# A change to a kernel

A Trainium2 kernel in raw Bass. Each change is traced through the code before it is run; then its result is given, and at the end why.

## The inputs

From the reference program:

~~~python
D_MODEL = 1024
BATCH = 1
SEQ = 1024
DEPTH = 1
D_MIX = D_MODEL
D_CONV = D_MIX // 2
N_CONV_HEADS = 8
CONV_WIDTH = 31
D_POOL = D_MIX - D_CONV
POOL_WINDOWS = (2, 4, 8, 16)
N_POOL_GROUPS = len(POOL_WINDOWS)
POOL_GROUP_DIM = D_POOL // N_POOL_GROUPS
D_IN = 2 * D_CONV + D_POOL
D_FF = 2816
FFN_CONV_WIDTH = 3
EPS = 1e-6
kernel_name = "hybrid_conformer_pool_convffn_block"
_drawn_inputs = setup_inputs
def setup_inputs(seed: int = 0) -> dict:
    key = jax.random.key(seed)
    ks = jax.random.split(key, 17)
    f32 = jnp.float32
    L = DEPTH
    def nrm(k, shape, scale):
        return jax.random.normal(k, shape, f32) * scale
    return {
        "x": jax.random.normal(ks[0], (BATCH, SEQ, D_MODEL), f32),
        "norm_mix_g": 1.0 + nrm(ks[1], (L, D_MODEL), 0.05),
        "w_in": nrm(ks[2], (L, D_MODEL, D_IN), D_MODEL ** -0.5),
        "conv_a_w": nrm(ks[3], (L, CONV_WIDTH, D_CONV), CONV_WIDTH ** -0.5),
        "conv_a_b": nrm(ks[4], (L, D_CONV), 0.02),
        "ln_a_g": 1.0 + nrm(ks[5], (L, D_CONV), 0.05),
        "ln_a_b": nrm(ks[6], (L, D_CONV), 0.02),
        "pool_w": nrm(ks[7], (L, N_POOL_GROUPS, POOL_GROUP_DIM, POOL_GROUP_DIM), POOL_GROUP_DIM ** -0.5),
        "pool_scale": 1.0 + nrm(ks[8], (L, D_POOL), 0.1),
        "w_out": nrm(ks[9], (L, D_MIX, D_MODEL), D_MIX ** -0.5),
        "norm_ffn_g": 1.0 + nrm(ks[10], (L, D_MODEL), 0.05),
        "w_up": nrm(ks[11], (L, D_MODEL, 2 * D_FF), D_MODEL ** -0.5),
        "conv_f_w": nrm(ks[12], (L, FFN_CONV_WIDTH, D_FF), FFN_CONV_WIDTH ** -0.5),
        "conv_f_b": nrm(ks[13], (L, D_FF), 0.02),
        "w_down": nrm(ks[14], (L, D_FF, D_MODEL), D_FF ** -0.5),
        "norm_final_g": 1.0 + nrm(ks[15], (D_MODEL,), 0.05),
    }
def setup_inputs(seed=0):
    import zlib
    import numpy as np
    out = dict(_drawn_inputs(seed))
    spreads = {}
    factors = {'conv_a_b': 3.925, 'ln_a_b': 7.258, 'conv_f_b': 6.64}
    for name, (base, spread) in spreads.items():
        noise = np.random.default_rng([zlib.crc32(name.encode()), seed]).standard_normal(out[name].shape)
        drawn = base * np.exp(spread * noise) if base else spread * noise
        out[name] = __import__('jax').numpy.asarray(drawn.astype(out[name].dtype))
    for name, factor in factors.items():
        out[name] = (out[name] * factor).astype(out[name].dtype)
    return out
~~~

## The kernel

This version passes the check below. Parts that the changes do not touch are left out, as marked.

~~~python
from contextlib import ExitStack
import concourse.bass as bass
from concourse import mybir
P = 128
BANK = 512
F32 = mybir.dt.float32
F32R = mybir.dt.float32r
ALU = mybir.AluOpType
ACT = mybir.ActivationFunctionType
def hybrid_block(nc, x, norm_mix_g, w_in, conv_a_w, conv_a_b, ln_a_g, ln_a_b, pool_w, pool_scale,
                 w_out, norm_ffn_g, w_up, conv_f_w, conv_f_b, w_down, norm_final_g, out):
    _, SEQ, D = x.shape
    DEPTH, TAPS, D_CONV = conv_a_w.shape
    GROUPS, GDIM = pool_w.shape[1:3]
    D_FF = w_down.shape[1]
    FTAPS = conv_f_w.shape[1]
    WINDOWS = (2, 4, 8, 16)
    EPS = 1e-6
    KT = D // P
    TT = SEQ // P
    HALF = SEQ // 2
    HT = TT // 2
# ... lines 23 to 26 left out
    assert DEPTH == 1 and SEQ == D == 2 * BANK and GDIM == P and GROUPS == CT == 4
# ... lines 28 to 112 left out
    def down_slot(m):
        return (m + 3) % 4
# ... lines 115 to 124 left out
    with ExitStack() as ctx:
        def sb(name, shape, dt=F32):
            return ctx.enter_context(nc.sbuf_tensor(name, shape, dt))
        def sem(name):
            return ctx.enter_context(nc.semaphore(name))
        ROWS = TAPS + 4
        BIAS, LN_G, LN_B, SCALE = range(TAPS, ROWS)
# ... lines 132 to 142 left out
        with ExitStack() as mixer:
            def early(name, shape, dt=F32):
                return mixer.enter_context(nc.sbuf_tensor(name, shape, dt))
            w_hi, w_lo = [], []
            for b in range(2):
                w_hi.append(early(f"w_hi{b}", [P, 2 * D], F32R))
                w_lo.append(early(f"w_lo{b}", [P, 2 * D], F32R))
# ... lines 150 to 152 left out
            gain = early("gain", [P, D])
            prod = early("prod", [P, RING, HALF])
            conv = early("conv", [P, 2, CT, HALF])
            w_hi.append(early("w_hi2", [P, 2 * D], F32R))
            w_lo.append(early("w_lo2", [P, 2 * D], F32R))
            tokens = shared("tokens", [P, GROUPS, SEQ], F32)
            w_hi.append(early("w_hi3", [P, 2 * D], F32R))
            w_lo.append(early("w_lo3", [P, 2 * D], F32R))
# ... lines 161 to 169 left out
        with nc.sbuf_tensor("last_hi", [P, SEQ], F32R) as last_hi:
            with nc.sbuf_tensor("unused", [P, SEQ], F32):
                with nc.sbuf_tensor("junk", [P, 2, SEQ], F32) as junk:
                    final_gain = shared("final_gain", [P, D], F32)
# ... lines 174 to 185 left out
        raw = sb("raw", [P, 2, 2 * D])
        x_sb = sb("x_sb", [P, TT, D])
# ... lines 188 to 197 left out
        IN, FFN, FINAL, LN = range(4)
        sumsq = sb("sumsq", [P, 3, TT])
        std = sb("std", [P, 4, TT])
        rstd = sb("rstd", [P, 4, TT])
# ... lines 202 to 215 left out
        def gate_raw(f):
            return raw[:, 1, 0:SEQ] if f == 1 else raw[:, 0, 0:SEQ]
        def value_raw(f):
            return raw[:, 1, SEQ:2 * SEQ] if f == 1 else raw[:, 0, SEQ:2 * SEQ]
        def factor_raw(f, k):
            low, high = slice(0, HALF), slice(HALF, SEQ)
# ... lines 222 to 224 left out
        def down_raw(q):
            return raw[:, 1, q * HALF:(q + 1) * HALF]
# ... lines 227 to 249 left out
        def part_operand(k):
            low, high = slice(0, HALF), slice(HALF, SEQ)
# ... lines 252 to 257 left out
        slot = [ctx.enter_context(nc.psum_tensor(f"slot{s}", [P, 2 * BANK], F32)) for s in range(4)]
        def slot_of(n):
            return slot[SLOT[n]]
# ... lines 261 to 268 left out
        stored = [sem(f"stored{b}") for b in range(4)]
# ... lines 270 to 277 left out
        squares_done = sem("squares_done")
        std_done = sem("std_done")
        rstd_done = sem("rstd_done")
# ... lines 281 to 315 left out
        x2_done = sem("x2_done")
# ... lines 317 to 319 left out
        value1_loaded = [sem(f"value1_loaded{a}") for a in range(2)]
        down_loaded = [sem(f"down_loaded{kk}") for kk in range(2)]
        part_factor = sem("part_factor")
        part_added = sem("part_added")
        a11_hi_done = sem("a11_hi_done")
        a11_ready = sem("a11_ready")
        odd_hi_done = sem("odd_hi_done")
        odd_ready = sem("odd_ready")
        d1_sum = sem("d1_sum")
        d2_sum = sem("d2_sum")
        d12_hi_done = sem("d12_hi_done")
        d12_ready = sem("d12_ready")
        d3_sum = sem("d3_sum")
        d3_hi_done = sem("d3_hi_done")
        d3_ready = sem("d3_ready")
        d4_sum = sem("d4_sum")
        d4_hi_done = sem("d4_hi_done")
        d4_ready = sem("d4_ready")
        final_gain_loaded = sem("final_gain_loaded")
        block_hi = sem("block_hi")
        block_lo = sem("block_lo")
        first_lo = sem("first_lo")
        factor_done = sem("factor_done")
        p1_copied = sem("p1_copied")
        sum_step = sem("sum_step")
        a22_copied = sem("a22_copied")
        a22_hi_done = sem("a22_hi_done")
        a22_ready = sem("a22_ready")
        s1_sum = sem("s1_sum")
        s1_hi_done = sem("s1_hi_done")
        s1_ready = sem("s1_ready")
        s2_sum = sem("s2_sum")
        s2_hi_done = sem("s2_hi_done")
        s2_ready = sem("s2_ready")
        s3_part = sem("s3_part")
        s3_sum = sem("s3_sum")
        s3_hi_done = sem("s3_hi_done")
        s3_ready = sem("s3_ready")
        s4_part = sem("s4_part")
        s4_sum = sem("s4_sum")
        s4_hi_done = sem("s4_hi_done")
# ... lines 361 to 369 stand in the diff
            ("t1", 0, 1), ("t1", 0, 0), ("t1", 1, 1), ("t1", 1, 0), ("t1", 2, 0), ("t1", 3, 0), ("t1", 2, 1),
            ("t1", 3, 1), ("t1", 4), ("t1", 5), ("t1", 6), ("t1", 7), ("diff", 0), ("ya", 0, 0), ("ya", 0, 1),
            ("diff", 1), ("yb", 0), ("ya", 0, 2), ("ya", 0, 3), ("yb", 1), ("diff", 2), ("diff", 3), ("yb", 2),
            ("yb", 3), ("t2", 0), ("t2", 1), ("ya", 1, 0), ("ya", 1, 1), ("ya", 1, 2), ("ya", 1, 3), ("t2", 2),
            ("t2", 3)]
        LO_PIECES = [
            ("t1", 1, 0), ("t1", 0, 0), ("t1", 2, 0), ("t1", 3, 0), ("t1", 0, 1), ("t1", 3, 1), ("t1", 1, 1),
            ("t1", 2, 1), ("t1", 4), ("t1", 5), ("t1", 6), ("t1", 7), ("diff", 0), ("ya", 0, 0), ("ya", 0, 1),
            ("diff", 1), ("yb", 0), ("ya", 0, 2), ("ya", 0, 3), ("yb", 1), ("diff", 2), ("diff", 3), ("yb", 2),
            ("yb", 3), ("t2", 0), ("t2", 1), ("ya", 1, 0), ("ya", 1, 1), ("ya", 1, 2), ("ya", 1, 3), ("t2", 2),
            ("t2", 3)]
        HI_DONE = {piece: n + 1 for n, piece in enumerate(HI_PIECES)}
        LO_DONE = {piece: n + 1 for n, piece in enumerate(LO_PIECES)}
        JOINED = {(0, 0): 1, (0, 1): 1, (1, 0): 2, (1, 1): 2, (2, 0): 3, (2, 1): 3, (3, 0): 4, (3, 1): 4}
        LIGHT = {(0, 0): 5, (0, 1): 20, (1, 0): 11, (2, 0): 11, (1, 1): 12, (3, 0): 10, (2, 1): 14, (3, 1): 14}
        FIRST_TAPS = [(0, 0), (0, 1), (1, 0), (1, 1), (2, 0), (2, 1), (3, 0), (3, 1)]
        PRODUCTS = [
            (0, 0, 2, 3), (0, 0, 1, 2), (0, 0, 3, 5), (0, 1, 1, 4), (0, 1, 5, 6), (0, 1, 9, 10), (0, 1, 7, 8),
            (0, 1, 4, 5), (0, 1, 6, 7), (0, 1, 10, 11), (0, 1, 8, 9), (0, 1, 13, 14), (0, 1, 12, 13),
            (0, 1, 11, 12), (0, 1, 15, 17), (1, 0, 2, 3), (1, 0, 1, 2), (0, 1, 14, 15), (0, 1, 17, 18),
            (1, 0, 3, 5), (1, 0, 7, 8), (1, 0, 5, 7), (0, 1, 18, 20), (1, 0, 8, 10), (1, 1, 2, 3), (1, 1, 1, 2),
            (2, 0, 1, 2), (1, 0, 10, 11), (2, 0, 4, 5), (2, 0, 3, 4), (2, 0, 2, 3), (1, 1, 3, 4), (2, 0, 5, 6),
            (2, 0, 7, 8), (2, 1, 1, 2), (2, 0, 8, 9), (2, 0, 6, 7), (1, 1, 5, 7), (2, 0, 10, 11), (1, 1, 4, 5),
            (2, 0, 9, 10), (3, 0, 2, 3), (3, 0, 1, 2), (3, 0, 3, 5), (1, 1, 7, 8), (3, 1, 1, 2), (3, 0, 7, 8),
            (3, 0, 5, 6), (1, 1, 8, 10), (3, 0, 6, 7), (3, 1, 3, 4), (3, 0, 9, 10), (3, 0, 8, 9), (3, 1, 2, 3),
            (2, 1, 3, 4), (2, 1, 2, 3), (1, 1, 10, 11), (2, 1, 5, 6), (3, 1, 4, 6), (1, 1, 11, 12), (2, 1, 8, 9),
            (3, 1, 6, 7), (2, 1, 4, 5), (3, 1, 7, 8), (2, 1, 9, 10), (2, 1, 6, 8), (2, 1, 10, 11), (3, 1, 8, 9),
            (2, 1, 11, 13), (3, 1, 9, 10), (2, 1, 13, 14), (3, 1, 10, 14)]
        ADDS = [
            (0, 0, 1, 5), (0, 1, 1, 14), (1, 0, 1, 2), (0, 1, 14, 15), (1, 0, 2, 3), (0, 1, 15, 16), (1, 0, 3, 4),
            (0, 1, 16, 17), (1, 0, 4, 5), (0, 1, 17, 18), (1, 0, 5, 6), (0, 1, 18, 19), (1, 0, 6, 8),
            (0, 1, 19, 20), (1, 0, 8, 9), (1, 1, 1, 2), (1, 0, 9, 10), (2, 0, 1, 2), (1, 0, 10, 11), (2, 0, 2, 3),
            (1, 1, 2, 3), (2, 0, 3, 5), (1, 1, 3, 4), (2, 0, 5, 8), (2, 1, 1, 2), (2, 0, 8, 9), (1, 1, 4, 5),
            (2, 0, 9, 10), (1, 1, 5, 7), (2, 0, 10, 11), (3, 0, 1, 5), (1, 1, 7, 8), (3, 0, 5, 7), (3, 1, 1, 2),
            (3, 0, 7, 9), (1, 1, 8, 9), (3, 0, 9, 10), (3, 1, 2, 4), (2, 1, 2, 3), (1, 1, 9, 10), (2, 1, 3, 4),
            (1, 1, 10, 12), (3, 1, 4, 5), (2, 1, 4, 5), (3, 1, 5, 6), (2, 1, 5, 6), (3, 1, 6, 8), (2, 1, 6, 11),
            (3, 1, 8, 9), (2, 1, 11, 12), (3, 1, 9, 12), (2, 1, 12, 14), (3, 1, 12, 14)]
        def counted(table):
            return {step: n + 1 for n, step in enumerate((j, h, s) for j, h, a, e in table for s in range(a, e))}
        first_count = {jh: n + 1 for n, jh in enumerate(FIRST_TAPS)}
        product_count = counted(PRODUCTS)
        add_count = counted(ADDS)
        in_order = [step for step, n in sorted(product_count.items(), key=lambda item: item[1])]
        conv_sum = {jh: slot[CONV_SLOT][:, b * HALF:(b + 1) * HALF]
# ... lines 414 to 431 left out
        def half_of(buf, columns, t):
            if columns:
                return buf.rearrange("p (k n) -> p k n", k=KT)[:, :, t * P:(t + 1) * P]
            return buf[:, t * D:(t + 1) * D]
# ... lines 436 to 443 left out
        def tile_of(m):
            q = m - HT
            return q, slice(m * P, (m + 1) * P), slice(q * P, (q + 1) * P)
        def psum_half(n, b):
            return slot_of(n)[:, b * BANK:(b + 1) * BANK].rearrange("p (k n) -> p k n", k=HT)
        block = ctx.enter_context(nc.Block())
        @block.sync
        def _(sp):
            def load_x(m):
                sp.dma_start(x_sb[:, m, :], x_rows[:, m, :]).then_inc(x_loaded[m], 16)
            def load_gain(src):
                sp.dma_start(gain[:, :], src.broadcast_to([P, D])).then_inc(gain_loaded, 16)
            def load_unit(q):
                if q >= 2 + POOL_UNITS:
                    sp.wait_ge(lo_done, 2 * (q - 2 - POOL_UNITS) + 2)
                elif q >= 2:
                    sp.wait_ge(lo_pool_done, half_count(q - 2, 1))
# ... lines 461 to 464 left out
                sp.dma_start(whole(raw[:, q % 2, :], q < U_OUT), src).then_inc(raw_loaded[q % 2], 16)
            def load_half(q, t):
                at = IN_COLS[q] + t * P
                sp.dma_start(half_of(raw[:, q, :], True, t), w_in_v[:, :, at:at + P]).then_inc(half_loaded[2 * q + t], 16)
            def load_gate(f):
                if f > 1:
                    sp.wait_ge(block_lo, lo_count(BLOCK["up", 0 if f == 2 else f - 1, T4]))
                src = w_up_v[:, :, f * P:(f + 1) * P]
                sp.dma_start(gate_raw(f).rearrange("p (k n) -> p k n", k=KT), src)\
                  .then_inc(gate1_loaded if f == 1 else gate_loaded, 16)
            def load_value(f, a):
                if f > 1:
                    sp.wait_ge(block_lo, lo_count(BLOCK["up", 0 if f == 2 else f - 1, B22 if a else T3]))
                src = w_up_v[:, a * HT:(a + 1) * HT, D_FF + f * P:D_FF + (f + 1) * P]
                sp.dma_start(value_raw(f)[:, a * HALF:(a + 1) * HALF].rearrange("p (k n) -> p k n", k=HT), src)\
# ... lines 480 to 484 left out
            def load_down(i, kk):
# ... lines 486 to 489 left out
                sp.wait_ge(block_lo, lo_count(BLOCK[last_read]))
                sp.dma_start(raw[:, 1, kk * SEQ:(kk + 1) * SEQ], w_down_v[:, 2 * i + kk, :])\
                  .then_inc(down_loaded[kk], 16)
            sp.dma_start(gain_part[:, :], norm_mix_g.rearrange("a (p c) -> (a p) c", p=P)).then_inc(gain_part_loaded, 16)
# ... lines 494 to 503 left out
            def load_rows(dst, at, src):
                rows = src.rearrange("r (c p) -> (r c) p", p=P)
                n = rows.shape[0]
                sp.dma_start(dst[at:at + n, :], rows).then_inc(consts_loaded, 16)
                return at + n
            load_rows(head_rows, load_rows(head_rows, 0, conv_a_w[0]), conv_a_b)
            at = load_rows(rest_rows, load_rows(rest_rows, 0, conv_f_w[0]), conv_f_b)
            for v in (ln_a_g, ln_a_b, pool_scale):
                at = load_rows(rest_rows, at, v)
            sp.dma_start(pw_raw, pool_w_v).then_inc(pool_w_loaded, 16)
            for q in range(2, U_FFN):
                load_unit(q)
            sp.wait_ge(pe_done, J_POOL[-1] + 1)
            load_gain(norm_ffn_g)
            sp.wait_ge(lo_done, 2 * (U_FFN - POOL_UNITS) - 2)
            load_up(0)
            sp.wait_ge(lo_done, 2 * (U_FFN - POOL_UNITS))
            load_gate(1)
            load_value(1, 0)
            load_value(1, 1)
            for j in range(CT):
                for h in range(2):
                    sp.wait_ge(conv_done[h], JOINED[j, h])
                load_x(HT + j)
            load_up(2)
            load_down(0, 0)
            load_down(0, 1)
            for i in range(1, LAST):
                load_up(2 * i + 1)
                load_down(i, 0)
                load_down(i, 1)
                load_up(2 * i + 2)
            load_up(FT - 1)
            load_down(LAST, 0)
            load_down(LAST, 1)
            sp.wait_ge(pe_done, J["up", FT - 1, B22] + 1)
            sp.dma_start(final_gain[:, :], norm_final_g.rearrange("(a d) -> a d", a=1).broadcast_to([P, D]))\
              .then_inc(final_gain_loaded, 16)
            for m in range(TT - 1):
                if m in POOL_TILES:
                    sp.wait_ge(pool_out_ready, POOL_TILES.index(m) + 1)
                else:
                    sp.wait_ge(out_ready, out_count(m))
# ... lines 547 to 553 stand in the diff
                sp.wait_ge(stored[b], 16 * (3 if b == 3 else 2))
        @block.gpsimd
        def _(pool):
            nc.gpsimd.memset(ident[:, :], 0.0).then_inc(ident_ready, 1)
            pool.wait_ge(ident_ready, 1)
            nc.gpsimd.affine_select(out=ident[:, :], in_=ident[:, :], compare_op=ALU.not_equal, fill=1.0,
                                    base=0, pattern=[[-1, P]], channel_multiplier=1).then_inc(ident_ready, 1)
            nc.gpsimd.memset(eps[:, :], EPS).then_inc(small_ready, 1)
            for t in range(WINDOWS[-1]):
                nc.gpsimd.memset(inv_count[:, t:t + 1], 1.0 / (t + 1)).then_inc(small_ready, 1)
            def half_lo(q, t):
                s = W_SLOT[q]
                pool.wait_ge(hi_done, half_count(q, t))
                nc.gpsimd.tensor_tensor(half_of(w_lo[s][:, :], True, t), half_of(raw[:, q % 2, :], True, t),
                                        half_of(w_hi[s][:, :].bitcast(F32), True, t),
                                        ALU.subtract).then_inc(lo_pool_done, 1)
            def window(g, b):
                before = sum(WINDOW_STEPS[k] - (WINDOW_STEPS[k + 1] if k + 1 < GROUPS else 0) for k in range(g + 1, GROUPS))
                if b == 0:
                    pool.wait_ge(tokens_ready, GROUPS - g)
                if g == GROUPS - 1:
                    if b == 0:
                        pool.wait_ge(u_done, CT)
                elif b == (g + 1) % 2:
                    pool.wait_ge(d_step, 3 * (GROUPS - 1 - g))
                w, dst = 2 ** b, tmp[:, b % 2, :]
                src = tmp[:, (b + 1) % 2, :] if b else tokens[:, g, :]
                if before + b:
                    pool.wait_ge(window_step, before + 2 * b)
                nc.gpsimd.tensor_tensor(dst[:, w:SEQ], src[:, w:SEQ], src[:, 0:SEQ - w],
                                        ALU.add).then_inc(window_step, 1)
                nc.gpsimd.tensor_copy(dst[:, 0:w], src[:, 0:w]).then_inc(window_step, 1)
            def add(j, h, s):
                n = product_count[j, h, s]
                if s == 1:
                    pool.wait_ge(first_tap_done, first_count[j, h])
                else:
                    pool.wait_ge(light_step, add_count[j, h, s - 1])
                pool.wait_ge(product_done, n)
                dst = conv[:, h, j, (s if h == 0 else 0):HALF]
                nc.gpsimd.tensor_tensor(dst, dst, prod[:, (n - 1) % RING, (s if h == 0 else 0):HALF],
# ... lines 595 to 801 left out
            for n, m in enumerate(POOL_TILES):
                at = m % 2 * D
                if m >= HT:
                    pool.wait_ge(stored[m % 4], 16)
                pool.wait_ge(scaled, n + 1)
                nc.gpsimd.tensor_tensor(raw[:, m % 4 // 2, at:at + D], x_sb[:, m, :], final_gain[:, :],
                                        ALU.mult).then_inc(pool_out_ready, 1)
        @block.scalar
        def _(act):
            def norm_std(row, m):
# ... lines 812 to 817 left out
                src = slot[down_slot(m)][:, :] if row == FINAL else x_sb[:, m, :]
# ... lines 819 to 821 left out
                nc.scalar.activation(std[:, row, m:m + 1], sumsq[:, row, m:m + 1], ACT.Sqrt,
                                     bias=eps[:, 0:1], scale=1.0 / D).then_inc(std_done, 1)
            def transposed_hi(n, m, rows=slice(0, KT)):
                act.wait_ge(pe_done, n + 1)
                nc.scalar.activation(act_hi[:, rows, m * P:(m + 1) * P],
                                     slot_of(n)[:, :].rearrange("p (k n) -> p k n", k=KT)[:, rows, :],
                                     ACT.Copy).then_inc(act_hi_done, 1)
            def half_hi(q, t):
# ... lines 830 to 841 left out
                nc.scalar.activation(half_of(w_hi[s][:, :], columns, t),
                                     half_of(raw[:, q % 2, :], columns, t), ACT.Copy).then_inc(hi_done, 1)
# ... lines 844 to 847 left out
            def t1_half_hi(m, r):
                transposed_hi(J_T1[m], m, slice(r * HT, (r + 1) * HT))
            def consts_out(b):
                consts = slot_of(J_CONST)
                if b == 0:
                    act.wait_ge(pe_done, J_CONST + 1)
                    nc.scalar.activation(chan_head[:, :], consts[:, 0:HEAD], ACT.Copy).then_inc(chan_ready, 1)
                else:
                    nc.scalar.activation(chan_rest[:, :], consts[:, BANK:BANK + REST_ROWS],
                                         ACT.Copy).then_inc(chan_ready, 1)
# ... lines 858 to 862 left out
            def pool_w_hi():
                act.wait_ge(pool_w_loaded, 16)
                act.wait_ge(normed, TT)
                nc.scalar.activation(pw_hi[:, :, :], pw_raw, ACT.Copy).then_inc(pw_done, 1)
# ... lines 867 to 873 left out
            def pool_tokens(g):
# ... lines 875 to 877 left out
                nc.scalar.activation(tokens[:, g, a:SEQ], slot_of(n)[:, a:SEQ], ACT.Copy).then_inc(tokens_ready, 1)
            def pool_tokens_half():
                n = J_IN[2 * CT + 2]
                act.wait_ge(tokens_half_made, 1)
                nc.scalar.activation(tokens[:, 1, 0:HALF], slot_of(n)[:, 0:HALF], ACT.Copy)\
                  .then_inc(tokens_half_read, 1)
            def first_tap(j, h):
# ... lines 885 to 892 left out
                nc.scalar.activation(conv[:, h, j, :], u[:, j, h * HALF:(h + 1) * HALF], ACT.Identity,
                                     scale=chan_col(j, TAPS - 1), bias=chan_col(j, BIAS))\
                  .then_inc(first_tap_done, 1)
            u_seen = set()
            def product(j, h, s):
# ... lines 898 to 908 left out
                nc.scalar.activation(prod[:, (n - 1) % RING, a - h * HALF:HALF], u[:, j, a - s:(h + 1) * HALF - s],
                                     ACT.Copy, scale=chan_col(j, TAPS - 1 - s)).then_inc(product_done, 1)
# ... lines 911 to 920 left out
            def ln_z(h, i):
                a = h * HT
                act.wait_ge(ln_shift_done, a + i + 1)
                bank = slice((i % 2) * BANK, (i % 2 + 1) * BANK)
                nc.scalar.activation(conv[:, h, i, :], slot_of(J_LN[h][i // 2])[:, bank], ACT.Identity,
                                     bias=shift[:, a + i:a + i + 1],
                                     scale=rstd[:, LN, a + i:a + i + 1]).then_inc(z_done, 1)
            def ln_silu(h, j):
                n = J_BACK[h][j // 2]
                y = slot_of(n)[:, (j % 2) * BANK:(j % 2 + 1) * BANK]
                act.wait_ge(pe_done, n + 1)
                nc.scalar.activation(y, y, ACT.Silu, scale=chan_col(j, LN_G),
                                     bias=chan_col(j, LN_B)).then_inc(silu_done, 1)
                act.wait_ge(silu_done, h * CT + j + 1)
                nc.scalar.activation(act_hi[:, j, h * HALF:(h + 1) * HALF], y,
                                     ACT.Copy).then_inc(act_hi_done, 1)
            def diff_hi(n):
# ... lines 938 to 943 left out
                nc.scalar.activation(act_hi[:, CT + g, :], tokens[:, g, :], ACT.Copy).then_inc(act_hi_done, 1)
            def pool_output(n):
                g = GROUPS - 1 - n
                act.wait_ge(pe_done, J_POOL[n] + 1)
                nc.scalar.activation(act_hi[:, CT + g, :], slot_of(J_POOL[n])[:, :], ACT.Copy,
                                     scale=chan_col(g, SCALE)).then_inc(act_hi_done, 1)
            def block_high(*key):
# ... lines 951 to 978 left out
                nc.scalar.activation(block_at(n, 0), block_raw(n), ACT.Copy).then_inc(block_hi, 1)
            def a22_high(m):
                q, cols, pair = tile_of(m)
                act.wait_ge(pe_done, J_T2[m] + 1)
                nc.scalar.activation(act_lo_f[:, HT:KT, cols], psum_half(J_T2[m], 1), ACT.Copy)\
                  .then_inc(a22_copied, 1)
                nc.scalar.activation(act_hi[:, HT:KT, cols], psum_half(J_T2[m], 1), ACT.Copy)\
                  .then_inc(a22_hi_done, 1)
            def s1_high(m):
                q, cols, pair = tile_of(m)
                act.wait_ge(s1_sum, q + 1)
                nc.scalar.activation(act_hi[:, 0:HT, cols], act_lo_f[:, 0:HT, cols], ACT.Copy).then_inc(s1_hi_done, 1)
            def s2_high(m):
                q, cols, pair = tile_of(m)
                act.wait_ge(s2_sum, q + 1)
                nc.scalar.activation(sums[:, q, S2, 0], sums_f[:, q, S2, 1], ACT.Copy).then_inc(s2_hi_done, 1)
            def s3_high(m):
                q, cols, pair = tile_of(m)
                act.wait_ge(s3_sum, q + 1)
                nc.scalar.activation(sums[:, q, S3, 0], sums_f[:, q, S3, 1], ACT.Copy).then_inc(s3_hi_done, 1)
            def s4_high(m):
                q, cols, pair = tile_of(m)
                act.wait_ge(s4_sum, q + 1)
                nc.scalar.activation(sums[:, q, S4, 0], sums_f[:, q, S4, 1], ACT.Copy).then_inc(s4_hi_done, 1)
# ... lines 1003 to 1007 left out
            def p1_copy(f):
# ... lines 1009 to 1012 left out
                nc.scalar.activation(u2_buf(f), slot[gate_slot(f)][:, 0:BANK], ACT.Copy).then_inc(p1_copied, 1)
            def last_tap(f):
# ... lines 1015 to 1020 left out
                nc.scalar.activation(gv_bufs(f)[2], slot[gate_slot(f)][:, :], ACT.Identity,
                                     scale=fchan_col(f, FTAPS - 1), bias=fchan_col(f, FTAPS))\
# ... lines 1023 to 1026 left out
            def gv_high(f):
# ... lines 1028 to 1030 left out
                nc.scalar.activation(gv_bufs(f)[0], gv_bufs(f)[2], ACT.Copy).then_inc(gv_hi_done, 1)
            def a11_high(i):
# ... lines 1033 to 1035 left out
                nc.scalar.activation(a11_hi[:, :], even_f[:, 0:HALF], ACT.Copy).then_inc(a11_hi_done, 1)
            def d3_high(i):
                act.wait_ge(d3_sum, i + 1)
                nc.scalar.activation(s34_hi[:, 0, :], s34_f[:, 0, :], ACT.Copy).then_inc(d3_hi_done, 1)
            def odd_high(i):
                act.wait_ge(gated, 2 * i + 2)
                nc.scalar.activation(odd_hi[:, :], odd_f[:, :], ACT.Copy).then_inc(odd_hi_done, 1)
            def d12_high(i):
# ... lines 1044 to 1046 left out
                nc.scalar.activation(s12_hi[:, :, :], s12_f[:, :, :], ACT.Copy).then_inc(d12_hi_done, 1)
            def d4_high(i):
                act.wait_ge(d4_sum, i + 1)
                nc.scalar.activation(s34_hi[:, 1, :], s34_f[:, 1, :], ACT.Copy).then_inc(d4_hi_done, 1)
# ... lines 1051 to 1290 left out
                silu(fv - 2)
                p1_copy(fu)
                high_run(i, 6, 7)
                d12_high(i)
                high_run(i, 7, 8)
                odd_high(i)
                high_run(i, 8, 9)
                d4_high(i)
                high_run(i, 9, 13)
                last_tap(fu)
                high_run(i, 13, 15)
                silu(fu)
                high_run(i, 15, 17)
                if i < LAST - 1:
                    a11_high(i + 1)
                    d3_high(i + 1)
                    high_run(i, 17, 18)
                    p1_copy(fv)
                    high_run(i, 18, 21)
                    high_run(i + 1, 0, 2)
                    last_tap(fv)
                    high_run(i + 1, 2, 6)
                else:
                    high_run(i, 17, 18)
                    p1_copy(fv)
                    high_run(i, 18, 21)
                    down_high(LAST, 0)
                    down_high(LAST, 1)
                    last_tap(fv)
                    down_high(LAST, 2)
                    gv_high(fu)
                    down_high(LAST, 3)
                    silu(fv)
                    gv_high(fv)
            nc.scalar.activation(warm_end[:, :], eps[:, :], ACT.Sqrt)
            act.wait_ge(gv_lo_done, len(WHOLE))
            for m in range(TT - 1):
                act.wait_ge(x2_done, m + 1)
                norm_std(FINAL, m)
                if m in POOL_TILES:
                    act.wait_ge(rstd_done, 2 * TT + m + 1)
                    nc.scalar.activation(x_sb[:, m, :], slot[down_slot(m)][:, :], ACT.Copy,
                                         scale=rstd[:, FINAL, m:m + 1]).then_inc(scaled, 1)
            def half_squares(c, total):
                act.wait_ge(x2_done, TT + c)
                act.wait_ge(squares_done, 3 * TT - 1 + c)
                cols = slice(c * BANK, (c + 1) * BANK)
                nc.scalar.activation(junk[:, 1, cols], slot[down_slot(TT - 1)][:, cols], ACT.Square, accum_out=total).then_inc(squares_done, 1)
            first_sum, first_mean = sumsq[:, IN, 0:1], std[:, IN, 0:1]
            half_squares(0, first_sum)
            act.wait_ge(squares_done, 3 * TT)
            nc.scalar.activation(first_mean, first_sum, ACT.Identity, bias=eps[:, 0:1], scale=1.0 / D)\
              .then_inc(half_sum_done, 1)
            half_squares(1, sumsq[:, FINAL, TT - 1:TT])
            act.wait_ge(squares_done, 3 * TT + 1)
# ... lines 1346 to 1351 stand in the diff
                n = row * TT + m + 1
                if row == IN and m >= 2:
                    dve.wait_ge(pe_done, J_T1[m - 2] + 1)
                dve.wait_ge(std_done, n)
                nc.vector.reciprocal(rstd[:, row, m:m + 1], std[:, row, m:m + 1]).then_inc(rstd_done, 1)
                dve.wait_ge(rstd_done, n)
                if row == FINAL:
                    dve.wait_ge(final_gain_loaded, 16)
                elif row == FFN:
                    dve.wait_ge(gain_loaded, 16)
                else:
                    dve.wait_ge(gain_made, 1)
                if row == FINAL:
                    if m >= 4:
                        dve.wait_ge(stored[m % 4], 16)
                    dst, done = raw[:, m % 4 // 2, (m % 2) * D:(m % 2 + 1) * D], out_ready
                else:
                    dst, done = tmp[:, m % 2, :], normed
                g = final_gain if row == FINAL else gain
                src = slot[down_slot(m)][:, :] if row == FINAL else x_sb[:, m, :]
                nc.vector.scalar_tensor_tensor(dst, src, rstd[:, row, m:m + 1], g[:, :],
                                               ALU.mult, ALU.mult).then_inc(done, 1)
            def gain_out():
                dve.wait_ge(pe_done, J_GAIN + 1)
                nc.vector.tensor_copy(gain[:, :].rearrange("p (q c) -> p c q", c=KT),
                                      slot_of(J_GAIN)[:, :].rearrange("p (c q) -> p c q", c=KT)).then_inc(gain_made, 1)
            def transposed_lo(n, m, count, rows=slice(0, KT)):
                dve.wait_ge(act_hi_done, count)
                cols = slice(m * P, (m + 1) * P)
                nc.vector.tensor_tensor(act_lo[:, rows, cols],
                                        slot_of(n)[:, :].rearrange("p (k n) -> p k n", k=KT)[:, rows, :],
                                        act_hi[:, rows, cols].bitcast(F32), ALU.subtract).then_inc(act_lo_done, 1)
            def unit_lo(q, t):
                s, columns = W_SLOT[q], q < U_OUT
                dve.wait_ge(hi_done, 2 * q + t + 1)
                nc.vector.tensor_tensor(half_of(w_lo[s][:, :], columns, t),
                                        half_of(raw[:, q % 2, :], columns, t),
                                        half_of(w_hi[s][:, :].bitcast(F32), columns, t),
                                        ALU.subtract).then_inc(lo_done, 1)
            def t1_lo(m):
                transposed_lo(J_T1[m], m, HI_DONE["t1", m])
            def t1_half_lo(m, r):
                transposed_lo(J_T1[m], m, HI_DONE["t1", m, r], slice(r * HT, (r + 1) * HT))
# ... lines 1395 to 1397 left out
            def tap(j, h):
# ... lines 1399 to 1403 left out
                if s == LIGHT[j, h]:
# ... lines 1405 to 1414 left out
                    op = nc.vector.tensor_scalar(dst, u[:, j, a - s:e - s], tap, None, ALU.mult)
                else:
                    dve.wait_ge(conv_step, last_step[j, h])
                    op = nc.vector.scalar_tensor_tensor(dst, u[:, j, a - s:e - s], tap, dst, ALU.mult, ALU.add)
# ... lines 1419 to 1434 left out
            def make_u(j, half=None):
# ... lines 1436 to 1439 left out
                nc.vector.tensor_tensor(u[:, j, a:e], slot_of(J_IN[2 * j])[:, a:e], tmp[:, j % 2, a:e],
                                        ALU.mult).then_inc(u_half_done if half == 0 else u_done, 1)
            def pool_difference(g):
# ... lines 1443 to 1448 left out
                nc.vector.tensor_tensor(edge[:, 0:w - 1], sums[:, 0:w - 1], inv_count[:, 0:w - 1],
                                        ALU.mult).then_inc(d_step, 1)
                nc.vector.scalar_tensor_tensor(tokens[:, g, w - 1:SEQ], sums[:, w - 1:SEQ], 1.0 / w,
                                               tokens[:, g, w - 1:SEQ], ALU.mult, ALU.subtract)\
# ... lines 1453 to 1456 left out
            def ln_stat(h, i):
                n = J_LN[h][i // 2]
                dve.wait_ge(pe_done, n + 1)
                nc.vector.bn_stats(bn[:, h * HT + i, :], slot_of(n)[:, (i % 2) * BANK:(i % 2 + 1) * BANK])\
# ... lines 1461 to 1466 left out
            def ln_shift(h, b):
                a, n = h * HT + 2 * b, 2 * h + b + 1
                dve.wait_ge(ln_std_done, n)
                nc.vector.reciprocal(rstd[:, LN, a:a + 2], std[:, LN, a:a + 2]).then_inc(ln_rstd_done, 1)
                dve.wait_ge(ln_rstd_done, n)
                for i in range(a, a + 2):
                    nc.vector.tensor_scalar(shift[:, i:i + 1], mean_var[:, i, 0:1], rstd[:, LN, i:i + 1], -1.0,
                                            ALU.mult, ALU.mult).then_inc(ln_shift_done, 1)
            def ya_lo(h, j):
                cols = slice(h * HALF, (h + 1) * HALF)
                dve.wait_ge(act_hi_done, HI_DONE["ya", h, j])
                nc.vector.tensor_tensor(act_lo[:, j, cols],
                                        slot_of(J_BACK[h][j // 2])[:, (j % 2) * BANK:(j % 2 + 1) * BANK],
# ... lines 1480 to 1494 left out
            def yb_lo(n):
                g = GROUPS - 1 - n
                dve.wait_ge(act_hi_done, HI_DONE["yb", n])
                nc.vector.scalar_tensor_tensor(act_lo[:, CT + g, :], slot_of(J_POOL[n])[:, :],
                                               chan_col(g, SCALE), act_hi[:, CT + g, :].bitcast(F32),
                                               ALU.mult, ALU.subtract).then_inc(act_lo_done, 1)
# ... lines 1501 to 1549 left out
            def u2_make(f):
                x6 = slot[value_slot(f)][:, BANK:2 * BANK]
# ... lines 1552 to 1554 left out
            def u3_make(f):
                x7 = slot[gate_slot(f)][:, BANK:2 * BANK]
# ... lines 1557 to 1559 left out
            def value_high_half(f):
                x5, x6 = (slot[value_slot(f)][:, b * BANK:(b + 1) * BANK] for b in range(2))
# ... lines 1562 to 1564 left out
            def gate_high_half(f):
                x7 = slot[gate_slot(f)][:, BANK:2 * BANK]
                dve.wait_ge(pe_done, J["up", f, T4] + 1)
                nc.vector.tensor_tensor(x7, u2_buf(f), x7, ALU.add).then_inc(sum_step, 1)
            def value_low_half(f):
                x5 = slot[value_slot(f)][:, 0:BANK]
                dve.wait_ge(pe_done, J["up", f, B22] + 1)
                nc.vector.tensor_tensor(x5, u2_buf(f), x5, ALU.add).then_inc(sum_step, 1)
            def gate(f):
                t, ps = gv_bufs(f)[2], slot[gate_slot(f)]
                dve.wait_ge(last_tap_done, f + 1)
                for s in (1, 2):
                    if s == 2:
                        dve.wait_ge(gate_one, f + 1)
                    nc.vector.scalar_tensor_tensor(t[:, s:SEQ], ps[:, 0:SEQ - s],
                                                   fchan_col(f, FTAPS - 1 - s), t[:, s:SEQ],
                                                   ALU.mult, ALU.add).then_inc(gate_one if s == 1 else gate_taps, 1)
            def gate_times_value(f):
# ... lines 1583 to 1585 left out
                nc.vector.tensor_tensor(t, t, slot[value_slot(f)][:, :], ALU.mult).then_inc(gated, 1)
# ... lines 1587 to 1633 left out
            def add_down(m):
                dve.wait_ge(pe_done, J["down", LAST, m] + 1)
                dve.wait_ge(part_added, part_count(LAST - 1, 6, 1))
                ps = slot[down_slot(m)][:, :]
                nc.vector.tensor_tensor(ps, x_sb[:, m, :], ps, ALU.add).then_inc(x2_done, 1)
            def add_pair(i, k, p):
# ... lines 1640 to 1648 left out
                dst = x_sb[:, HT * h + 2 * p:HT * h + 2 * p + 2, c * BANK:(c + 1) * BANK]
                nc.vector.tensor_tensor(dst, dst, slot[part_slot(i, p)][:, :].rearrange("p (a n) -> p a n", a=2),
# ... lines 1651 to 1890 left out
                u2_make(fu)
                add_pair(i, 0, 0)
                d12_low(i)
                add_pair(i, 0, 1)
                u3_make(fu)
                odd_low(i)
                value_high_half(fu)
                add_part(i, 1)
                gate_high_half(fu)
                d4_low(i)
                add_part(i, 2)
                gate(fu)
                value_low_half(fu)
                add_pair(i, 3, 0)
                gate_times_value(fu)
                add_pair(i, 3, 1)
                add_part(i, 4)
                if i < LAST - 1:
                    d3_make(i + 1)
                    a11_low(i + 1)
                    add_part(i, 5)
                    d3_low(i + 1)
                    add_part(i, 6)
                u2_make(fv)
                u3_make(fv)
                value_high_half(fv)
                gate_high_half(fv)
                gate(fv)
            add_part(LAST - 1, 5)
            gv_low(FT - 2)
            value_low_half(FT - 1)
            gate_times_value(FT - 1)
            add_pair(LAST - 1, 6, 0)
            gv_low(FT - 1)
            add_pair(LAST - 1, 6, 1)
            dve.wait_ge(block_lo, lo_count(len(BLOCKS) - 1))
            def add_half(c):
                dve.wait_ge(pe_done, J["down", LAST, TT - 1, c] + 1)
                dve.wait_ge(part_added, part_count(LAST - 1, 6, 1))
                cols = slice(c * BANK, (c + 1) * BANK)
                ps = slot[down_slot(TT - 1)][:, cols]
                nc.vector.tensor_tensor(ps, x_sb[:, TT - 1, cols], ps, ALU.add).then_inc(x2_done, 1)
# ... lines 1933 to 1949 stand in the diff
                add_down(m)
# ... lines 1951 to 1959 stand in the diff
            def slot_read(n):
                if SLOT[n] in last_in:
                    pe.wait_ge(*read[last_in[SLOT[n]]])
                last_in[SLOT[n]] = n
            def three_passes(out_ap, st, mv, first, last, onto=False):
                for s, v in ((0, 0), (0, 1), (1, 0)):
                    mm = nc.tensor.matmul(out_ap, st[s], mv[v], start=first and s == v == 0,
                                          stop=last and s == 1, skip_group_check=onto)
                return mm
            act = (act_hi, act_lo)
            bank = [slice(0, BANK), slice(BANK, 2 * BANK)]
            def constants():
                pe.wait_ge(consts_loaded, 16 * 7)
                slot_read(J_CONST)
                ps = slot_of(J_CONST)
                nc.tensor.transpose(ps[:, 0:HEAD], head_rows[0:HEAD, :], ident[0:HEAD, 0:HEAD])
                mm = nc.tensor.transpose(ps[:, BANK:BANK + REST_ROWS], rest_rows[0:REST_ROWS, :],
                                         ident[0:REST_ROWS, 0:REST_ROWS])
                mm.then_inc(pe_done, 1)
            def gain_rows():
                pe.wait_ge(gain_part_loaded, 16)
                pe.wait_ge(ident_ready, 2)
                slot_read(J_GAIN)
                for c in range(KT):
                    mm = nc.tensor.transpose(slot_of(J_GAIN)[:, c * P:(c + 1) * P],
                                             gain_part[:, c:c + 1].broadcast_to([P, P]), ident[:, :])
                mm.then_inc(pe_done, 1)
            def transpose_tile(n, m, count):
                slot_read(n)
                pe.wait_ge(normed, count)
                for k in range(KT):
                    mm = nc.tensor.transpose(slot_of(n)[:, k * P:(k + 1) * P], tmp[:, m % 2, k * P:(k + 1) * P],
                                             ident[:, :])
                mm.then_inc(pe_done, 1)
            def t1(m):
                pe.wait_ge(ident_ready, 2)
                transpose_tile(J_T1[m], m, m + 1)
            def column_part(ps, s, t, h, rows=range(KT), first=0, last=KT - 1):
                w = [whole(b[s][:, :], True)[:, :, t * P:(t + 1) * P] for b in (w_hi, w_lo)]
                for k in rows:
                    mm = three_passes(ps[:, bank[h]], [b[:, k, :] for b in w],
# ... lines 2001 to 2043 left out
            def ln_tokens(h, b):
# ... lines 2045 to 2047 left out
                for i in range(2):
                    for j in range(CT):
                        cols = slice((2 * b + i) * P, (2 * b + i + 1) * P)
                        mm = nc.tensor.transpose(slot_of(n)[:, i * BANK + j * P:i * BANK + (j + 1) * P],
                                                 conv[:, h, j, cols], ident[:, :])
                mm.then_inc(pe_done, 1)
            def ln_back(h, b):
                n = J_BACK[h][b]
                slot_read(n)
                for i in range(HT):
                    pe.wait_ge(z_done, HT * h + i + 1)
                    for jj in range(2):
                        at = (2 * b + jj) * P
                        mm = nc.tensor.transpose(slot_of(n)[:, jj * BANK + i * P:jj * BANK + (i + 1) * P],
# ... lines 2062 to 2065 left out
            def out(m, r):
# ... lines 2067 to 2071 left out
                cols = slice(m * P, (m + 1) * P)
# ... lines 2073 to 2096 left out
            def product(f, k):
                n = BLOCK["up", f, k]
                out_ap, first = {
                    B11: (slot[gate_slot(f)][:, bank[0]], True),
                    B21: (slot[gate_slot(f)][:, bank[0]], False),
                    T3: (slot[gate_slot(f)][:, bank[1]], True),
                    T4: (slot[gate_slot(f)][:, bank[1]], False),
                    T1: (slot[value_slot(f)][:, bank[0]], True),
                    B22: (slot[value_slot(f)][:, bank[0]], False),
                    T2: (slot[value_slot(f)][:, bank[1]], True)}[k]
# ... lines 2107 to 2151 left out
            def part(i, k):
# ... lines 2153 to 2157 left out
                for p in range(2):
# ... lines 2159 to 2162 left out
                    for b in range(2):
                        cols = slice((2 * p + b) * P, (2 * p + b + 1) * P)
                        mm = three_passes(slot[part_slot(i, p)][:, bank[b]], [hi[:, cols], lo[:, cols]],
                                          [block_at(n, v) for v in range(2)], first, True, not first)
                    mm.then_inc(pe_done, 1)
            def slot_free(m):
                return (scaled, POOL_TILES.index(m) + 1) if m in POOL_TILES else (out_ready, out_count(m))
            def down_row(m, kk):
# ... lines 2171 to 2178 left out
                cols = slice(m * P, (m + 1) * P)
                hi, lo, t = gv_bufs(2 * LAST + kk)
                for h in range(2):
# ... lines 2182 to 2184 left out
                    mm = three_passes(slot[down_slot(m)][:, bank[h]], [hi[:, cols], lo[:, cols]],
# ... lines 2186 to 2188 left out
            def last_down_tile():
                m = TT - 1
                pe.wait_ge(*slot_free(m - HT))
                cols = slice(m * P, (m + 1) * P)
                for h in range(2):
                    for kk in range(2):
                        hi, lo, t = gv_bufs(2 * LAST + kk)
                        n = BLOCK["down", LAST, 2 * kk + h]
                        mm = three_passes(slot[down_slot(m)][:, bank[h]], [hi[:, cols], lo[:, cols]],
# ... lines 2198 to 2202 left out
            def idle_turns(s, b, count):
                for n in range(count):
                    at = b * BANK + n % HT * P
                    nc.tensor.transpose(slot[s][:, at:at + P], ident[:, :], ident[:, :])
# ... lines 2207 to 2365 left out
~~~

## The check

Each version is built for the chip and then run in the instruction-level simulator with its race detector on. The run must end, and the outputs must be finite and agree with the reference within bounds. A version can fail by a data race, a semaphore race, a deadlock, NaN or inf, wrong values, a read of memory that it has not written, or a refusal by the build. The simulator fills memory that was never written with NaN and refuses most reads of bytes that still belong to an earlier tile. The race detector takes semaphore waits and drains, with what follows from them, as order. Queue order serves between TensorE's matmuls and transposes, except in the row-tile case below; on another engine it does not order a compute instruction's write after an earlier compute instruction's read, whatever the distance. It also counts as data races, when nothing orders them, two engines on one PSUM bank and 32-partition quadrant, reads included; two matmuls from different row tiles of one tiling mode into one bank and quadrant; and two Pool instructions in which different Q7 cores both read or both write the same 16 partitions, the cores being counted from each operand's start partition. A wait on an engine's compute instruction covers its earlier compute instructions. Most reads of SBUF or PSUM bytes last written under another tensor's name are refused, padding included.

## Change 1, to the kernel above

~~~diff
--- before.py
+++ after.py
@@ -361,9 +361,11 @@
         s4_ready = sem("s4_ready")
         out_ready = sem("out_ready")
         half_sum_done = sem("half_sum_done")
+        half_gained = sem("half_gained")
+        half_scaled = sem("half_scaled")
         pool_out_ready = sem("pool_out_ready")
         scaled = sem("scaled")
-        POOL_TILES = (2, TT - 3)
+        POOL_TILES = (2, HT)
         def out_count(m):
             return sum(k not in POOL_TILES for k in range(m + 1))
         HI_PIECES = [
@@ -547,7 +549,10 @@
                 sp.dma_start(out_rows[:, m, :], raw[:, m % 4 // 2, (m % 2) * D:(m % 2 + 1) * D])\
                   .then_inc(stored[m % 4], 16)
             for c in range(2):
-                sp.wait_ge(out_ready, out_count(TT - 2) + 1 + c)
+                if c == 0:
+                    sp.wait_ge(half_scaled, 1)
+                else:
+                    sp.wait_ge(out_ready, out_count(TT - 2) + 1)
                 sp.dma_start(out_rows[:, TT - 1, c * BANK:(c + 1) * BANK],
                              raw[:, 1, D + c * BANK:D + (c + 1) * BANK]).then_inc(stored[3], 16)
             for b in range(4):
@@ -1346,6 +1351,10 @@
             act.wait_ge(half_sum_done, 1)
             nc.scalar.activation(std[:, FINAL, TT - 1:TT], sumsq[:, FINAL, TT - 1:TT], ACT.Sqrt,
                                  bias=first_mean, scale=1.0 / D).then_inc(std_done, 1)
+            act.wait_ge(half_gained, 1)
+            act.wait_ge(rstd_done, 3 * TT)
+            nc.scalar.activation(raw[:, 1, D:D + BANK], raw[:, 1, D:D + BANK], ACT.Copy,
+                                 scale=rstd[:, FINAL, TT - 1:TT]).then_inc(half_scaled, 1)
         @block.vector
         def _(dve):
             def norm_apply(row, m):
@@ -1933,17 +1942,19 @@
             def final_scale(m):
                 dve.wait_ge(std_done, 2 * TT + m + 1)
                 nc.vector.reciprocal(rstd[:, FINAL, m:m + 1], std[:, FINAL, m:m + 1]).then_inc(rstd_done, 1)
-            def apply_halves():
+            def gain_first_half():
+                dve.wait_ge(x2_done, TT)
+                dve.wait_ge(stored[3], 16)
+                nc.vector.tensor_tensor(raw[:, 1, D:D + BANK], slot[down_slot(TT - 1)][:, 0:BANK], final_gain[:, 0:BANK],
+                                        ALU.mult).then_inc(half_gained, 1)
+            def apply_second_half():
                 m = TT - 1
                 dve.wait_ge(std_done, 3 * TT)
                 nc.vector.reciprocal(rstd[:, FINAL, m:m + 1], std[:, FINAL, m:m + 1]).then_inc(rstd_done, 1)
                 dve.wait_ge(rstd_done, 3 * TT)
-                dve.wait_ge(stored[3], 16)
-                for c in range(2):
-                    cols = slice(c * BANK, (c + 1) * BANK)
-                    nc.vector.scalar_tensor_tensor(raw[:, 1, D + c * BANK:D + (c + 1) * BANK], slot[down_slot(m)][:, cols],
-                                                   rstd[:, FINAL, m:m + 1], final_gain[:, cols],
-                                                   ALU.mult, ALU.mult).then_inc(out_ready, 1)
+                nc.vector.scalar_tensor_tensor(raw[:, 1, D + BANK:2 * D], slot[down_slot(m)][:, BANK:D],
+                                               rstd[:, FINAL, m:m + 1], final_gain[:, BANK:D],
+                                               ALU.mult, ALU.mult).then_inc(out_ready, 1)
             for m in range(TT - 1):
                 if m - 1 in POOL_TILES:
                     final_scale(m - 1)
@@ -1951,9 +1962,10 @@
                 if m and m - 1 not in POOL_TILES:
                     norm_apply(FINAL, m - 1)
             add_half(0)
+            gain_first_half()
             add_half(1)
             norm_apply(FINAL, TT - 2)
-            apply_halves()
+            apply_second_half()
         @block.tensor
         def _(pe):
             last_in = {}
~~~

### Trace

1. Hunks in order (TT = 8, HT = 4, D = 1024, BANK = 512).
- Two new semaphores, `half_gained` and `half_scaled`; `POOL_TILES` goes from (2, 5) to (2, 4). This touches `out_count`, `slot_free`, `scaled`, `pool_out_ready`, `stored`.
- SP: the store of `raw[:, 1, 1024:1536]` waits `half_scaled >= 1`; the store of `raw[:, 1, 1536:2048]` waits `out_ready >= out_count(6) + 1`.
- ScalarE: a new in-place Copy on `raw[:, 1, 1024:1536]` with scale `rstd[:, FINAL, 7]`, after `half_gained >= 1` and `rstd_done >= 24`.
- VectorE: `apply_halves` is split. `gain_first_half` reads bank 0 of `slot[down_slot(7)]` and `final_gain[:, 0:512]`, and writes `raw[:, 1, 1024:1536]`. `apply_second_half` handles bank 1 and drops its `stored[3]` wait.
- VectorE order: `gain_first_half()` stands between `add_half(0)` and `add_half(1)`.

2. The tail on VectorE. `down_slot(7) = 10 % 4 = 2`, so tile 7 is in `slot[2]`, shape [128, 1024] fp32: columns 0:512 are one 2 KiB bank, columns 512:1024 the next. `x2_done` counts: `add_down(0..6)` gives 1 to 7, `add_half(0)` gives 8, `add_half(1)` gives 9. `gain_first_half` waits `x2_done >= TT` = 8, so its read of bank 0 follows the write by `add_half(0)` through a semaphore. That read after write is closed.

3. The tail on ScalarE. `half_squares(0, first_sum)` waits `x2_done >= TT + 0` = 8 and `squares_done >= 23`, then runs `activation(junk[:, 1, cols], slot[down_slot(TT - 1)][:, cols], ACT.Square, ...)` with `cols` = 0:512. It reads bank 0 of `slot[2]` on all 128 partitions and raises `squares_done` to 24. `half_squares(1, ...)` waits `x2_done >= 9` and reads bank 1.

4. Is the new VectorE read of bank 0 ordered with the ScalarE Square on bank 0? Both are released by `x2_done >= 8`.
- VectorE before ScalarE: ScalarE would need a wait that covers `gain_first_half`. `half_gained` is waited on only after the final Sqrt, three activations after `half_squares(0)`. `x2_done >= 9` covers `gain_first_half`, because `add_half(1)` is later on VectorE, but that wait stands in `half_squares(1)`, after the bank 0 read. No order in this direction.
- ScalarE before VectorE: the waits of `gain_first_half` are `x2_done >= 8` and `stored[3] >= 16`. `stored[3] = 16` is the store of tile 3, issued by SP after `out_ready >= out_count(3)` = 3; it follows `norm_apply(FINAL, 3)` and thus ScalarE's `norm_std(FINAL, 3)` only. The earlier VectorE waits on ScalarE: the loop's last trip m = 6 runs `norm_apply(FINAL, 5)`, with `std_done >= 2*8 + 5 + 1` = 22. `add_half(0)` waits `pe_done` for the half of tile 7 and `part_added`; `last_down_tile` waits `slot_free(3)` = (`out_ready`, 3). None of these can follow `half_squares(0)`, which itself needs the completion of `add_half(0)`, and between `add_half(0)` and the new read only the two waits above stand.

5. What the old code relied on. `apply_halves` began with `dve.wait_ge(std_done, 3 * TT)`. `std_done` = 24 comes from the last Sqrt, later on ScalarE than both `half_squares`, and a wait on an engine's compute instruction covers its earlier compute instructions. The bank 0 read has now moved ahead of that wait. The Trainium skill's page "PSUM — Partial Sum Buffer" states that two engines on one bank and quadrant collide even when both only read, and the check counts this case as a data race. Finding: ScalarE's Square and VectorE's `tensor_tensor` both read bank 0 of `slot[2]`, all four quadrants, with nothing between them. The missing order is a property of the waits and holds on every schedule.

6. Bank 1. `add_half(1)` writes it; `half_squares(1)` reads after `x2_done >= 9`; `apply_second_half` reads after `std_done >= 24`. This chain is whole.

7. `POOL_TILES = (2, 4)`. `out_count(m)` for m = 0..6 is 1, 2, 2, 3, 3, 4, 5. `norm_apply(FINAL, ·)` runs for tiles 0, 1, 3, 5 in the loop and 6 after it, raising `out_ready` to 1, 2, 3, 4, 5, which agrees with SP's waits. `apply_second_half` gives 6 = `out_count(6) + 1`. One increment is gone and its wait went to `half_scaled`; the counts match.
- `rstd_done`: trip m = 1 gives tile 0 (17), m = 2 tile 1 (18), m = 3 `final_scale(2)` (19), m = 4 tile 3 (20), m = 5 `final_scale(4)` (21), m = 6 tile 5 (22), then tile 6 (23) and tile 7 (24). ScalarE's wait for m = 4 is `2*8 + 4 + 1` = 21. Tile order is kept.
- Pool, m = 4: `at` = 0, waits `stored[0] >= 16` and `scaled >= 2`, writes `raw[:, 0, 0:1024]`, the region tile 0 was stored from. Tile 5 on VectorE waits `stored[1] >= 16` before writing `raw[:, 0, 1024:2048]`.
- Deadlock? ScalarE at m = 4 waits for `final_scale(4)`, which needs `std_done >= 21`, raised just before by ScalarE; `final_scale(4)` stands at the head of trip 5 and needs nothing later. `slot_free` is used for m − 4 in `last_down_tile`: tile 3, not a Pool tile either way. The use in `down_row` is left out.
- ScalarE overwrites `x_sb[:, 4, :]` after `x2_done >= 5`, that is after `add_down(4)` has read it.
- `final_gain` on Pool at m = 4: `scaled >= 2` follows `rstd_done >= 21`, behind VectorE's `final_gain_loaded` wait in `norm_apply(FINAL, 0)`.

8. The `raw[:, 1, 1024:2048]` region. Tile 3 was stored from it. `gain_first_half` waits `stored[3] >= 16` before writing; `apply_second_half` comes later on the same sequencer, so the wait has already passed. At that time only tile 3's DMA uses `stored[3]`; the two half stores are issued after `half_scaled` and `out_ready >= 6`, both later. The final wait is 48 = three DMAs. No ambiguous value arises.

9. The new ScalarE Copy. It reads bytes written under the name `raw` by `gain_first_half` (`half_gained >= 1`) and `rstd[:, FINAL, 7]` (`rstd_done >= 24`). A Copy with a pointer scale on SBUF fp32 operands is legal for ScalarE; `product` has that form. VectorE's concurrent write goes to columns 1536:2048 of SBUF, disjoint bytes. No cycle: `apply_second_half` needs only `std_done >= 24`, raised before ScalarE's new waits. The value is (x · gain) · rstd, the same product up to rounding. `gain_first_half` has one PSUM input and one SBUF input, which VectorE allows. `final_gain` is covered by the earlier `final_gain_loaded` wait.

10. Space and semaphores. No buffer is added. Two semaphores are added; the total cannot be formed, since declarations are left out.

11. Weighing. Counts, values and operands close. One fault stands: the unordered pair of reads on bank 0 of `slot[2]` by `half_squares(0)` and `gain_first_half`. The forecast is that the build succeeds and the race detector reports a PSUM bank conflict in the tail.

Verdict before the run: it fails with a data race (chance of passing: 3 in 100).

### Result

The version failed with a data race.

~~~text
PsumBankConflict: PSUM bank conflict (core 0): DVE READ(slot2) and the earlier Activation READ(slot2) both use PSUM bank 4, partitions 0-31, and nothing orders them: the earlier instruction is Activation instruction #604 and engine DVE is only synchronized with Activation instructions through #601.
Prior Instruction I-3037 : ACT Activation wait:S[squares_done]>=23 out=[dt.float32@junk_set+1024:[[2048, 128], [1, 512]], dt.float32@sumsq_set:[[24, 128], [1, 1]]] in=[dt.float32@slot2_set:[[1024, 128], [1, 512]], 0, 1, 0] func=ActivationFunctionType.Square  update:S[squares_done]++1
Current Instruction I-4923 : DVE TensorTensor wait:S[stored3]>=16 out=[dt.float32@raw_set+3072:[[4096, 128], [1, 512]]] in=[dt.float32@slot2_set:[[1024, 128], [1, 512]], dt.float32@final_gain_set:[[1024, 128], [1, 512]]] op=AluOpType.mult  update:S[half_gained]++1
~~~

## Trying a fix

Steps 3 to 5 found this: I-3037 is the Square of `half_squares(0, first_sum)`, I-4923 the `tensor_tensor` of `gain_first_half`, both reading bank 0 of `slot[2]` (bank 4 in the message). VectorE is synchronized only through Activation #601, and the Square is #604. `squares_done >= 3 * TT` must precede the read.

~~~diff
--- before.py
+++ after.py
@@ -1944,4 +1944,5 @@
                 nc.vector.reciprocal(rstd[:, FINAL, m:m + 1], std[:, FINAL, m:m + 1]).then_inc(rstd_done, 1)
             def gain_first_half():
+                dve.wait_ge(squares_done, 3 * TT)
                 dve.wait_ge(x2_done, TT)
                 dve.wait_ge(stored[3], 16)
~~~

The Square waits for 23 and raises `squares_done` to 24, so the new wait puts VectorE's read after it. The Square needs only `add_half(0)` and earlier work, so no cycle forms. The increment to 25 needs `x2_done >= 9`, from `add_half(1)` behind the new wait, so it is ordered after that wait. Remaining risk: a second fault in the tail or in a left-out use of `POOL_TILES`, which the first report hid; the printed counts close, so this weighs little. Chance of passing: 93 in 100.

The patched version passed the check.

The patched version passed; it was not run on a chip. The patch cures the fault with a real order and keeps every hunk of the change. It gives up the overlap of the first Square with `gain_first_half`, and `add_half(1)`, later on VectorE, now also follows that Square. `dve.wait_ge(x2_done, TT)` is redundant behind the new wait. The try says that `squares_done >= 3 * TT` must precede the read; the opposite order, with ScalarE waiting for `half_gained` before the first Square, would also order this pair. `POOL_TILES = (2, HT)` passed with the rest but was not tested alone.

## Why change 1 failed

The rule is in the check and in the Trainium skill's page "PSUM — Partial Sum Buffer": two engines may not use one bank and quadrant at once, reads included. Before the change, `dve.wait_ge(std_done, 3 * TT)` in `apply_halves` protected the read. A chip is exposed too if the two reads overlap: that page reports error status 1004 and mostly wrong data for colliding readers; this version on a chip is not run.

The trace in hindsight. The forecast was right, and steps 4 and 5 decided it. Step 7 left the use of `slot_free` in `down_row` open as left out; the patched version keeps `POOL_TILES = (2, HT)` and passed, so the check finds no fault there. Step 10 could not total the semaphores; the build accepted the two new ones, which settles that doubt. The `squares_done` value 24 in step 3 rested partly on left-out lines of `norm_std`. The message only repeats the printed wait at 23; the passing patch bears the count out, since its wait for 24 is met and puts the read behind the Square.

To carry over. When a PSUM access is moved on one engine, list every other engine's access to the same bank and 32-partition quadrant, reads included, and find the waits that order each pair. A semaphore value that releases two readers does not order them with each other.
